# A change to a kernel

A Trainium2 kernel in Tile for eight cores. Each change is traced through the code before it is run; then its result is given, and at the end why.

## The inputs

From the reference program:

~~~python
D_MODEL = 1024
BATCH = 1
SEQ = 512
DEPTH = 2
BLOCK = 128
EPS = 1e-6
NEG = -1e30
MLA_HEADS = 8
MLA_Q_RANK = 256
MLA_KV_RANK = 128
MLA_NOPE = 64
MLA_ROPE = 32
MLA_V = 64
MLA_WIDTH = MLA_HEADS * MLA_V
ROPE_THETA = 10000.0
SWA_HEADS = 8
SWA_KV_HEADS = 2
SWA_GROUP = SWA_HEADS // SWA_KV_HEADS
SWA_HEAD_DIM = 64
SWA_WINDOW = 128
SWA_WIDTH = SWA_HEADS * SWA_HEAD_DIM
SWA_KV_WIDTH = SWA_KV_HEADS * SWA_HEAD_DIM
DIFF_HEADS = 4
DIFF_HEAD_DIM = 64
DIFF_WIDTH = DIFF_HEADS * 2 * DIFF_HEAD_DIM
REL_BUCKETS = 32
REL_MAX_DIST = 128
REL_HEADS = SWA_HEADS + DIFF_HEADS
N_BRANCH = 3
IN_SPLITS = (MLA_Q_RANK, MLA_KV_RANK, MLA_ROPE, MLA_WIDTH,
             SWA_WIDTH, SWA_KV_WIDTH, SWA_KV_WIDTH, SWA_WIDTH,
             DIFF_WIDTH, DIFF_WIDTH, DIFF_WIDTH, DIFF_WIDTH,
             N_BRANCH * D_MODEL)
IN_COLS = sum(IN_SPLITS)
kernel_name = "hybrid_mla_swa_diff_encoder"
_drawn_inputs = setup_float32
def setup_float32(seed: int = 0) -> dict:
    key = jax.random.key(0)
    ks = jax.random.split(key, 24)
    D, L = D_MODEL, DEPTH
    nrm = jax.random.normal
    f32 = jnp.float32
    return {
        "x": nrm(ks[0], (BATCH, SEQ, D), f32),
        "c": nrm(ks[1], (BATCH, D), f32),
        "w_ada": nrm(ks[2], (L, D, 3 * D), f32) * (0.5 * D ** -0.5),
        "b_ada": nrm(ks[3], (L, 3 * D), f32) * 0.01,
        "g_pre": 1.0 + 0.1 * nrm(ks[4], (L, D), f32),
        "g_post": 1.0 + 0.1 * nrm(ks[5], (L, D), f32),
        "w_in": nrm(ks[6], (L, D, IN_COLS), f32) * D ** -0.5,
        "g_q": 1.0 + 0.1 * nrm(ks[7], (L, MLA_Q_RANK), f32),
        "w_uq": nrm(ks[8], (L, MLA_Q_RANK, MLA_HEADS * (MLA_NOPE + MLA_ROPE)), f32) * MLA_Q_RANK ** -0.5,
        "g_kv": 1.0 + 0.1 * nrm(ks[9], (L, MLA_KV_RANK), f32),
        "w_ukv": nrm(ks[10], (L, MLA_KV_RANK, MLA_HEADS * (MLA_NOPE + MLA_V)), f32) * MLA_KV_RANK ** -0.5,
        "sink": nrm(ks[11], (L, SWA_HEADS), f32) * 0.5,
        "lam_q1": nrm(ks[12], (L, DIFF_HEAD_DIM), f32) * 0.1,
        "lam_k1": nrm(ks[13], (L, DIFF_HEAD_DIM), f32) * 0.1,
        "lam_q2": nrm(ks[14], (L, DIFF_HEAD_DIM), f32) * 0.1,
        "lam_k2": nrm(ks[15], (L, DIFF_HEAD_DIM), f32) * 0.1,
        "g_sub": 1.0 + 0.1 * nrm(ks[16], (L, 2 * DIFF_HEAD_DIM), f32),
        "w_o_mla": nrm(ks[17], (L, MLA_WIDTH, D), f32) * MLA_WIDTH ** -0.5,
        "w_o_swa": nrm(ks[18], (L, SWA_WIDTH, D), f32) * SWA_WIDTH ** -0.5,
        "w_o_diff": nrm(ks[19], (L, DIFF_WIDTH, D), f32) * DIFF_WIDTH ** -0.5,
        "w_out": nrm(ks[20], (L, D, D), f32) * D ** -0.5,
        "rel_bias": nrm(ks[21], (REL_BUCKETS, REL_HEADS), f32) * 0.5,
    }
def setup_float32(seed=0):
    import zlib
    import numpy as np
    out = dict(_drawn_inputs(seed))
    spreads = {}
    factors = {'b_ada': 3.018,
     'g_q': 8.0,
     'g_kv': 3.418,
     'sink': 32.763,
     'lam_q1': 3.156,
     'lam_k2': 13.18,
     'lam_q2': 2.846,
     'g_sub': 3.778,
     'rel_bias': 3.085}
    for name, (base, spread) in spreads.items():
        noise = np.random.default_rng([zlib.crc32(name.encode()), seed]).standard_normal(out[name].shape)
        drawn = base * np.exp(spread * noise) if base else spread * noise
        out[name] = __import__('jax').numpy.asarray(drawn.astype(out[name].dtype))
    for name, factor in factors.items():
        out[name] = (out[name] * factor).astype(out[name].dtype)
    return out
def setup_inputs():
    return {k: jnp.asarray(v).astype(jnp.bfloat16) for k, v in setup_float32(0).items()}
~~~

## The kernel

This version passes the check below. Parts that the changes do not touch are left out, as marked.

~~~python
import math
from contextlib import ExitStack
import ml_dtypes
import numpy as np
import concourse.bass as bass
from concourse import mybir
BF = mybir.dt.bfloat16
F32 = mybir.dt.float32
ACT = mybir.ActivationFunctionType
ALU = mybir.AluOpType
AX = mybir.AxisListType
D = 1024
S = 512
L = 2
EPS = 1e-6
# ... lines 16 to 18 left out
O_KB = 1440
O_ZB = 1696
O_QC = 2208
# ... lines 22 to 24 left out
O_G = 4256
GROUP = [list(range(8))]
# ... lines 27 to 46 left out
def _consts():
    bf = ml_dtypes.bfloat16
    ident = np.eye(128, dtype=np.float32).astype(bf)
    p = np.arange(128)
    pair = (p[:, None] % 64 == p[None, :] % 64).astype(np.float32)
# ... lines 52 to 65 left out
    sel = np.zeros((2, 128, 128), np.float32)
# ... lines 67 to 69 left out
def kernel(tc, ins, outs):
# ... lines 71 to 74 left out
    d_pair = nc.inline_tensor(c_pair, name="c_pair")
    d_tab = nc.inline_tensor(c_tab, name="c_tab")
    d_krtab = nc.inline_tensor(c_krtab, name="c_krtab")
# ... lines 78 to 80 left out
    pid = nc.sync.partition_id()
    half = pid % 2
    kvg = pid // 4
    dh = pid // 2
    pidv = nc.vector.partition_id()
    halfv = pidv % 2
    with ExitStack() as es:
        es.enter_context(tc.manual_schedule())
        wp = es.enter_context(tc.sbuf_pool(name="wp", bufs=1))
        tp = es.enter_context(tc.sbuf_pool(name="tp", bufs=1))
        ps_sc = es.enter_context(tc.psum_pool(name="ps_sc", bufs=2))
        ps_pj = es.enter_context(tc.psum_pool(name="ps_pj", bufs=2))
        ps_sm = es.enter_context(tc.psum_pool(name="ps_sm", bufs=2))
        def sc_tile():
            return ps_sc.tile([128, 2, 512], F32, name="sc")
        def pj_tile(shape=(128, 512)):
# ... lines 97 to 107 stand in the diff
        def wd(out, in_, depth=3):
            i = sd(out=out, in_=in_)
            if len(issued) >= depth:
# ... lines 111 to 121 stand in the diff
        for h in range(2):
# ... lines 123 to 130 stand in the diff
            f(out=t[:], in_=ins["w_ada"][l].rearrange("(p k) c -> p k c", k=8))
            wada[l] = t
        load_ada(0, sd)
        stg = wp.tile([88, 128], BF, name="stg")
        r0 = 0
        for n, m in (("b_ada", 24), ("g_pre", 8), ("g_post", 8), ("g_q", 2), ("g_kv", 1), ("g_sub", 1)):
# ... lines 137 to 165 stand in the diff
            wd(wo[0:64], ins["w_o_mla"][l].rearrange("(r p) c -> p r c", p=64))
            wd(wo[64:128], ins["w_o_swa"][l].rearrange("(r p) c -> p r c", p=64))
            wdf = wp.tile([128, 4, 128], BF, name=f"wod{l}", tag="wod")
            wd(wdf[:], ins["w_o_diff"][l].rearrange("(r p) c -> p r c", p=128))
            wt = wp.tile([128, 8, 1024], BF, name=f"wout{l}", tag="wout")
            s = ins["w_out"][l].rearrange("(k p) c -> p k c", p=128)
            for q in range(4):
                wd(wt[:, 2 * q:2 * q + 2, :], s[:, 2 * q:2 * q + 2, :])
            w["woms"], w["wod"], w["wout"] = wo, wdf, wt
        onehot = wp.tile([33, 2, 1024], BF, name="onehot")
        tabc = wp.tile([33, 2], BF, name="tabc")
# ... lines 177 to 184 stand in the diff
        A.activation(out=th[:], in_=cT[:], func=ACT.Tanh, scale=0.5)
        V.tensor_scalar(out=th[:], in0=th[:], scalar1=0.5, scalar2=0.5, op0=ALU.mult, op1=ALU.add)
        cact = wp.tile([128, 8], BF, name="c_act")
        V.tensor_tensor(out=cact[:], in0=th[:], in1=cT[:], op=ALU.mult)
        mhalf = wp.tile([128, 2], F32, name="mhalf")
        V.memset(mhalf[:], -0.5)
        def rsqrt(dst, ssq):
            pe = tp.tile([128, 1], F32, name="pe1", bufs=2)
            V.tensor_scalar(out=pe[:], in0=ssq, scalar1=EPS, scalar2=None, op0=ALU.add)
            P.tensor_tensor(out=dst, in0=pe[:], in1=mhalf[:, 0:1], op=ALU.pow)
# ... lines 195 to 202 left out
        def token_norm_T(xf):
            junk = tp.tile([128, 512], BF, name="junk")
            ssq = tp.tile([128, 1], F32, name="ssq", bufs=2)
            A.activation(out=junk[:], in_=xf[:], func=ACT.Square, scale=1.0 / 32, accum_out=ssq[:])
            r = pair_rsqrt(ssq)
            xr = tp.tile([128, 512], BF, name="xr")
            V.tensor_scalar(out=xr[:], in0=xf[:], scalar1=r[:], scalar2=None, op0=ALU.mult)
            pt = sm_tile([128, 4, 128], BF)
# ... lines 211 to 223 stand in the diff
            ps = sm_tile([128, 4], F32)
# ... lines 225 to 235 stand in the diff
            MOD[l] = (av, md)
        def gate_rows(l):
            av, md = MOD[l]
            gg = wp.tile([128, 8], BF, name=f"gg{l}")
            V.scalar_tensor_tensor(out=gg[:], in0=md[:, 16:24], scalar=0.25, in1=st[:, 64 + 8 * l:72 + 8 * l], op0=ALU.mult, op1=ALU.mult)
            ps = pj_tile()
            for k in range(8):
                h, j = divmod(k, 4)
                mm(ps[64 * h:64 * h + 64, 128 * j:128 * j + 128], lhsT=gg[:, k:k + 1].broadcast_to([128, 64]), rhs=ident[:], start=True, stop=True)
# ... lines 245 to 262 stand in the diff
            V.tensor_copy(tabb[:], tabc[:].unsqueeze(2).broadcast_to([33, 2, 128]))
            for v in range(2):
                for c in range(2):
                    ps = pj_tile()
# ... lines 267 to 276 left out
            rd(BS[:], 1, 383, 384)
        pst = sm_tile([128, 88], BF)
        T.transpose(pst[:], stg[:], ident[0:88, 0:88])
# ... lines 280 to 293 stand in the diff
        ropet = wp.tile([128, 512], F32, name="ropet")
        lt = wp.tile([1, 4, 128], BF, name="lamt")
        skt = wp.tile([1, 2], BF, name="skt")
# ... lines 297 to 306 left out
        def params():
# ... lines 308 to 321 left out
            for l in range(L):
# ... lines 323 to 327 left out
                for j in range(2):
                    g = st[:, 80 + 2 * l + j:81 + 2 * l + j]
                    for d0, d1, s0 in ((0, 96, 0), (96, 112, 80), (112, 128, 64)):
                        P.tensor_scalar(out=uqs[:, j, d0:d1], in0=wuq[:, l, j, s0:s0 + d1 - d0], scalar1=g, scalar2=None, op0=ALU.mult)
                ukvs = wp.tile([128, 128], BF, name=f"wukvs{l}")
                P.tensor_scalar(out=ukvs[:], in0=wukv[:, l, :], scalar1=st[:, 84 + l:85 + l], scalar2=None, op0=ALU.mult)
                W[l]["uq"], W[l]["ukv"] = uqs, ukvs
# ... lines 335 to 347 stand in the diff
                sq = tp.tile([128, 1], F32, name="lr_sq")
                jk = tp.tile([128, 256], BF, name="lr_jk")
                A.activation(out=jk[0:64, :], in_=ps[0:64, 0:256], func=ACT.Square, scale=1.0 / 16, accum_out=sq[0:64, :])
                A.activation(out=jk[64:128, 0:128], in_=ps[64:128, 0:128], func=ACT.Square, scale=math.sqrt(1.0 / 128), accum_out=sq[64:128, :])
                rr = tp.tile([128, 1], F32, name="lr_r")
                rsqrt(rr[:], sq[:])
# ... lines 354 to 394 stand in the diff
            def diff_scores(i):
                sc = sc_tile()
# ... lines 397 to 407 stand in the diff
                rd = tp.tile([128, 2], F32, name="rdd", bufs=2)
                V.reciprocal(rd[:], den[:, i, :])
                rl = tp.tile([128, 1], F32, name="rld", bufs=2)
                V.tensor_tensor(out=rl[:], in0=rd[:, 1:2], in1=w["nlam"], op=ALU.mult)
                A.activation(out=SB[:, i, 1, :], in_=SB[:, i, 1, :], func=ACT.Copy, scale=rl[:])
                a = tp.tile([128, 512], BF, name="ad", bufs=2)
                V.scalar_tensor_tensor(out=a[:], in0=SB[:, i, 0, :], scalar=rd[:, 0:1], in1=SB[:, i, 1, :], op0=ALU.mult, op1=ALU.add)
                return a
            def diff_T(i, a):
                pt = sm_tile([128, 4, 128], BF)
                for kt in range(4):
                    T.transpose(pt[:, kt, :], a[:, 128 * kt:128 * kt + 128], ident[:])
# ... lines 420 to 468 stand in the diff
            qTm = tp.tile([96, 512], BF, name="qTm")
# ... lines 470 to 489 stand in the diff
                for h in range(2):
                    b = 2 * h + u
                    lo, hi, o = band(b)
                    r = slice(64 * h, 64 * h + 64)
                    mm(sc[:, h, 0:128 * (hi - lo)], lhsT=q2[r, 128 * u:128 * u + 128], rhs=kT2[r, 128 * lo:128 * hi], start=True, stop=True)
                for h in range(2):
                    b = 2 * h + u
                    lo, hi, o = band(b)
# ... lines 498 to 556 stand in the diff
                    lo, hi, o = band(b)
                    for kt in range(lo, hi):
                        T.transpose(pt[:, n, :], pts[:, b, 128 * (kt - lo):128 * (kt - lo) + 128], ident[:])
# ... lines 560 to 596 stand in the diff
                mm(pc[:], lhsT=w["wod"][:, h, :], rhs=odG[:, 2 * h:2 * h + 2, :], start=(h == 0), stop=(h == 3))
# ... lines 598 to 610 stand in the diff
                    mm(pab[h][:, 0, 0:256], lhsT=w["woms"][0:64, r, :], rhs=oG[0:64, r, q], start=(r == 0), stop=(r == 7))
                    mm(pab[h][:, 1, 0:256], lhsT=w["woms"][64:128, r, :], rhs=oG[64:128, r, q], start=(r == 0), stop=(r == 7))
                V.scalar_tensor_tensor(out=ma[:, q], in0=gt[:, 0, q], scalar=1.0, in1=pab[h][:, 0, 0:256], op0=ALU.add, op1=ALU.mult)
# ... lines 614 to 621 stand in the diff
                    mm(py[64 * h:64 * h + 64, :], lhsT=mG[:, k, :], rhs=w["wout"][:, k, 512 * h:512 * h + 512], start=(k == 0), stop=(k == 7))
# ... lines 623 to 647 stand in the diff
        for k in range(8):
            h, j = divmod(k, 4)
            src = pt[:, j, 64 * h:64 * h + 64]
# ... lines 651 to 661 stand in the diff
~~~

## The check

Each version is built for the chip and then run in the instruction-level simulator with its race detector on. The run must end, and the outputs must be finite and agree with the reference within bounds. A version can fail by a data race, a semaphore race, a deadlock, NaN or inf, wrong values, a read of memory that it has not written, or a refusal by the build. The simulator fills memory that was never written with NaN and refuses most reads of bytes that still belong to an earlier tile. Tile gives a tile its slot at its first write; tiles of one tag take their slots in the order in which the code first writes them, while other ready work may be reordered; a deadlock over slots is found when the kernel is built.

## Change 1, to the kernel above

~~~diff
--- before.py
+++ after.py
@@ -97,11 +97,22 @@
             return ps_pj.tile(list(shape), F32, name="pj")
         def sm_tile(shape, dt):
             return ps_sm.tile(shape, dt, name="sm")
-        def gather(dst, src, pattern, kind="repeat"):
-            with tc.collective(replica_groups=GROUP, shared_outs=[dst], sems=1) as cc:
-                (recv,) = cc.sems
-                inc = cc.remote_dma_broadcast_einops(dst, src, remote_sem=recv, **{kind: pattern})
-                cc.wait_inc(recv, inc, acquire=[dst])
+        class Exchanges:
+            def __init__(self, dsts):
+                self.es = ExitStack()
+                self.cc = self.es.enter_context(tc.collective(replica_groups=GROUP, shared_outs=dsts, sems=len(dsts)))
+                self.left = list(self.cc.sems)
+            def send(self, dst, src, pattern, kind="repeat"):
+                sem = self.left.pop(0)
+                inc = self.cc.remote_dma_broadcast_einops(dst, src, remote_sem=sem, **{kind: pattern})
+                self.cc.wait_inc(sem, inc, acquire=[dst])
+            def close(self):
+                self.es.close()
+        T = nc.tensor
+        V = nc.vector
+        A = nc.scalar
+        P = nc.gpsimd
+        mm = T.matmul
         sd = nc.sync.dma_start
         sync_dep = mybir.DependencyInfo(mybir.DependencyClass.Sync, mybir.DependencyReason.DATA)
         issued = []
@@ -111,11 +122,8 @@
                 tc.add_manual_dep(i.ins, issued[-depth].ins.name, sync_dep, reason="pace")
             issued.append(i)
             return i
-        T = nc.tensor
-        V = nc.vector
-        A = nc.scalar
-        P = nc.gpsimd
-        mm = T.matmul
+        def hold(i, after):
+            tc.add_manual_dep(i.ins, after.ins.name, sync_dep, reason="pace")
         cT = wp.tile([128, 8], BF, name="cT")
         A.dma_start(out=cT[:], in_=ins["c"][0, :].rearrange("(p k) -> p k", p=128))
         x_bf = wp.tile([128, 512], BF, name="x_bf")
@@ -123,8 +131,13 @@
             sd(out=x_bf[64 * h:64 * h + 64, :], in_=ins["x"][0, :, 512 * h:512 * h + 512])
         ident = wp.tile([128, 128], BF, name="ident")
         A.dma_start(out=ident[:], in_=d_ident[:, :])
+        warm = wp.tile([1, 2], F32, name="warm")
+        V.memset(warm[:], 0.0)
+        A.activation(out=warm[:], in_=warm[:], func=ACT.Exp)
         pair = wp.tile([128, 128], F32, name="pair")
-        A.dma_start(out=pair[:], in_=d_pair[:, :])
+        for h in range(2):
+            r = slice(64 * h, 64 * h + 64)
+            V.tensor_copy(pair[r, :].rearrange("p (a b) -> p a b", a=2), ident[r, r].unsqueeze(1).broadcast_to([64, 2, 64]))
         wada = [None, None]
         def load_ada(l, f):
             t = wp.tile([128, 8, 384], BF, name=f"wada{l}", tag="wada")
@@ -137,29 +150,34 @@
             sd(out=stg[r0:r0 + 2 * m, :], in_=ins[n].rearrange("l (j p) -> (l j) p", p=128))
             r0 += 2 * m
         W = [dict() for _ in range(L)]
-        def win(l, name, offs, n, extra=None):
+        def win(l, name, offs, n, after=None):
             t = wp.tile([128, 8, n * len(offs) if isinstance(offs, list) else n], BF, name=f"w{name}{l}", tag="wg" if name == "g" else f"w{name}{l}")
             src = ins["w_in"][l]
             for i, off in enumerate(offs if isinstance(offs, list) else [offs]):
-                wd(t[:, :, n * i:n * i + n], src[:, bass.ds(off, n)].rearrange("(k p) c -> p k c", p=128))
+                d = wd(t[:, :, n * i:n * i + n], src[:, bass.ds(off, n)].rearrange("(k p) c -> p k c", p=128))
+                if after is not None:
+                    hold(d, after)
             W[l][name] = t
-        def load_lr(l):
+        def load_lr1(l):
             t = wp.tile([128, 8, 672], BF, name=f"wlr{l}")
-            src = ins["w_in"][l]
-            wd(t[:, :, 0:416], src[:, 0:416].rearrange("(k p) c -> p k c", p=128))
-            wd(t[:, :, 416:672], src[:, O_KB:O_KB + 256].rearrange("(k p) c -> p k c", p=128))
+            wd(t[:, :, 0:416], ins["w_in"][l][:, 0:416].rearrange("(k p) c -> p k c", p=128))
             W[l]["lr"] = t
+        def load_lr2(l, after=None):
+            i = wd(W[l]["lr"][:, :, 416:672], ins["w_in"][l][:, O_KB:O_KB + 256].rearrange("(k p) c -> p k c", p=128))
+            if after is not None:
+                hold(i, after)
         def load_a(l):
             win(l, "kc", O_KC + dh * 128, 128)
-            load_lr(l)
+            load_lr1(l)
+            load_lr2(l)
             win(l, "qc", O_QC + dh * 128, 128)
             win(l, "vc", O_VC + dh * 128, 128)
         def load_b(l):
             win(l, "z", [O_ZA + pid * 64, O_ZB + pid * 64], 64)
             win(l, "qb", O_QB + pid * 64, 64)
             win(l, "zc", O_ZC + dh * 128, 128)
-        def load_g(l):
-            win(l, "g", [O_G + b * 1024 + pid * 128 for b in range(3)], 128)
+        def load_g(l, after=None):
+            win(l, "g", [O_G + b * 1024 + pid * 128 for b in range(3)], 128, after)
         def load_o(l):
             w = W[l]
             wo = wp.tile([128, 8, 128], BF, name=f"woms{l}", tag="woms")
@@ -177,8 +195,10 @@
         V.memset(tabc[:], NEG)
         onesb = wp.tile([1, 128], F32, name="onesb")
         V.memset(onesb[:], 1.0)
-        mm4 = wp.tile([128, L, 4], F32, name="modm")
-        V.memset(mm4[:], 0.0)
+        xs = wp.tile([128, 260], F32, name="xs")
+        V.memset(xs[:, 256:260], 0.0)
+        mm1 = wp.tile([128, 4], F32, name="mm1")
+        V.memset(mm1[:], 0.0)
         lrb = wp.tile([128, 512], BF, name="lrb")
         V.memset(lrb[:], 0.0)
         th = wp.tile([128, 8], F32, name="c_th")
@@ -211,13 +231,23 @@
             for j in range(4):
                 T.transpose(pt[:, j, :], xr[:, 128 * j:128 * j + 128], ident[:])
             return pt
+        xrG = wp.tile([128, 8, 260], F32, name="xrG", tag="t8a")
+        mg1 = wp.tile([128, 8, 4], F32, name="mg1")
+        hT1 = wp.tile([128, 2, 8, 4, 64], BF, name="hT1")
+        def dests(l):
+            lrG = wp.tile([128, 8, 6, 64], BF, name=f"lrG{l}", tag="lrG")
+            odG = wp.tile([128, 8, 256], BF, name=f"odG{l}", tag="odG")
+            oG = wp.tile([128, 8, 512], BF, name=f"oG{l}", tag="oG")
+            mG = wp.tile([128, 8, 64], BF, name=f"mG{l}", tag="mG")
+            return lrG, odG, oG, mG
+        def opened(l, before, after):
+            t = dests(l)
+            lrG, odG, oG, mG = t
+            return t, Exchanges(before[:1] + [lrG[:]] + before[1:] + [odG[:], oG[64:128], oG[0:64], mG[:]] + after)
+        dst0, xc0 = opened(0, [xrG[:], mg1[:]], [hT1[:, 0], hT1[:, 1]])
         pt0 = token_norm_T(x_bf)
-        xrT = wp.tile([128, 8, 64], BF, name="xrT")
         for h in range(2):
-            V.tensor_copy(xrT[:, 4 * h:4 * h + 4, :], pt0[:, :, 64 * h:64 * h + 64])
-        xrG = wp.tile([128, 8, 8, 64], BF, name="xrG", tag="t8a")
-        gather(xrG[:].rearrange("p r k t -> p r (k t)"), xrT[:].rearrange("p k t -> p (k t)"), "R p f -> S p R f")
-        mg = wp.tile([128, L, 8, 4], F32, name="modg")
+            V.tensor_copy(xs[:, 128 * h:128 * h + 128].bitcast(BF).rearrange("p (j t) -> p j t", j=4), pt0[:, :, 64 * h:64 * h + 64])
         st = wp.tile([128, 88], F32, name="stT")
         MOD = [None, None]
         def ada(l):
@@ -225,11 +255,17 @@
             for j in range(3):
                 for k in range(8):
                     mm(ps[:, j:j + 1], lhsT=wada[l][:, k, 128 * j:128 * j + 128], rhs=cact[:, k:k + 1], start=(k == 0), stop=(k == 7))
-            V.tensor_copy(mm4[:, l, 0:3], ps[:, 0:3])
-            gather(mg[:, l], mm4[:, l, :], "R p f -> S p R f")
+            if l == 0:
+                last = V.tensor_copy(xs[:, 256:259], ps[:, 0:3])
+                xc0.send(xrG[:], xs[:], "R p f -> S p R f")
+            else:
+                last = V.tensor_copy(mm1[:, 0:3], ps[:, 0:3])
+                xc0.send(mg1[:], mm1[:], "R p f -> S p R f")
+            return last
         def mod(l):
             md = wp.tile([128, 24], F32, name=f"mod{l}")
-            V.tensor_tensor(out=md[:].rearrange("p (r j) -> p r j", j=3), in0=mg[:, l, :, 0:3],
+            src = xrG[:, :, 256:260] if l == 0 else mg1[:]
+            V.tensor_tensor(out=md[:].rearrange("p (r j) -> p r j", j=3), in0=src[:, :, 0:3],
                             in1=st[:, 24 * l:24 * l + 24].rearrange("p (r j) -> p r j", j=3), op=ALU.add)
             av = wp.tile([128, 8], F32, name=f"av{l}")
             V.scalar_tensor_tensor(out=av[:], in0=md[:, 8:16], scalar=1.0, in1=st[:, 48 + 8 * l:56 + 8 * l], op0=ALU.add, op1=ALU.mult)
@@ -245,18 +281,19 @@
             G = wp.tile([128, 512], F32, name=f"G{l}")
             A.copy(G[:], ps[:])
             W[l]["G"] = G
-        ada(0)
         win(0, "kc", O_KC + dh * 128, 128)
-        load_lr(0)
+        load_lr1(0)
+        last = ada(0)
+        load_lr2(0, after=last)
+        win(0, "qc", O_QC + dh * 128, 128)
+        krt = wp.tile([128, 64], F32, name="krt")
+        sd(out=krt[64:128, :], in_=d_krtab[bass.ds(pid * 64, 64), :])
         sd(out=onehot[:], in_=d_oh[:, :, :])
         sd(out=tabc[0:32, 0:1], in_=ins["rel_bias"][:, bass.ds(dh + 8, 1)])
         sd(out=tabc[0:32, 1:2], in_=ins["rel_bias"][:, bass.ds(pid, 1)])
-        win(0, "qc", O_QC + dh * 128, 128)
-        krt = wp.tile([128, 64], F32, name="krt")
-        sd(out=krt[64:128, :], in_=d_krtab[bass.ds(pid * 64, 64), :])
         win(0, "vc", O_VC + dh * 128, 128)
         tabb = wp.tile([33, 2, 128], BF, name="tabb")
-        bv = wp.tile([128, 2, 1024], BF, name="bv", tag="oG")
+        bv = wp.tile([128, 2, 1024], BF, name="bv", tag="wg")
         BS = wp.tile([128, 384], BF, name="B_swa")
         BD = wp.tile([128, 2, 512], BF, name="BD")
         def bias_rows():
@@ -280,14 +317,15 @@
         V.tensor_copy(st[:], pst[:])
         mod(0)
         av, md = MOD[0]
-        hT0 = wp.tile([128, 8, 8, 64], BF, name="hT0", tag="t8b")
+        hT0 = wp.tile([128, 2, 8, 4, 64], BF, name="hT0")
         for k in range(8):
-            if k in (1, 3, 5):
-                A.activation(out=hT0[:, :, k, :], in_=xrG[:, :, k, :], func=ACT.Identity, scale=av[:, k:k + 1], bias=md[:, k:k + 1])
+            dst, src = hT0[:, k // 4, :, k % 4, :], xrG[:, :, 32 * k:32 * k + 32].bitcast(BF)
+            if k in (1, 4, 6):
+                A.activation(out=dst, in_=src, func=ACT.Identity, scale=av[:, k:k + 1], bias=md[:, k:k + 1])
             else:
-                V.tensor_scalar(out=hT0[:, :, k, :], in0=xrG[:, :, k, :], scalar1=av[:, k:k + 1], scalar2=md[:, k:k + 1], op0=ALU.mult, op1=ALU.add)
+                V.tensor_scalar(out=dst, in0=src, scalar1=av[:, k:k + 1], scalar2=md[:, k:k + 1], op0=ALU.mult, op1=ALU.add)
         hOwn0 = wp.tile([128, 8, 64], BF, name="hOwn0")
-        V.tensor_copy(hOwn0[:].unsqueeze(1), hT0[:, bass.ds(pidv, 1), :, :])
+        V.tensor_copy(hOwn0[:].rearrange("p (a k) t -> p a k t", a=2).unsqueeze(2), hT0[:, :, bass.ds(pidv, 1), :, :])
         wuq = wp.tile([128, L, 2, 96], BF, name="wuq")
         wukv = wp.tile([128, L, 128], BF, name="wukv")
         sel = wp.tile([128, 128], BF, name="sel")
@@ -335,13 +373,15 @@
         def band(b):
             lo, hi = max(0, b - 1), min(4, b + 2)
             return lo, hi, lo - (b - 1)
-        def layer(l, hT, hOwn, xf):
+        def layer(l, hT, hOwn, xf, dst, xc):
             w = W[l]
+            lrG, odG, oG, mG = dst
             first, last = l == 0, l == L - 1
+            def hs(k, lo=0, hi=8):
+                return hT[:, k // 4, lo:hi, k % 4, :]
             kTd = tp.tile([128, 512], BF, name="kTd")
-            psl = [None]
             def do_lr():
-                ps = psl[0] = pj_tile()
+                ps = pj_tile()
                 for k in range(8):
                     mm(ps[0:64, 0:256], lhsT=hOwn[:, k, :], rhs=w["lr"][:, k, 0:256], start=(k == 0), stop=(k == 7))
                     mm(ps[64:128, 0:416], lhsT=hOwn[:, k, :], rhs=w["lr"][:, k, 256:672], start=(k == 0), stop=(k == 7))
@@ -354,41 +394,35 @@
                 ka = tp.tile([128, 32], F32, name="kr_a")
                 kb = tp.tile([128, 32], F32, name="kr_b")
                 hi = slice(64, 128)
+                A.copy(lrb[hi, 128:384], ps[hi, 160:416])
                 V.tensor_tensor(out=ka[hi, :], in0=ps[hi, 128:160], in1=krt[hi, 0:32], op=ALU.mult)
                 V.tensor_tensor(out=kb[hi, 0:16], in0=ps[hi, 144:160], in1=krt[hi, 32:48], op=ALU.mult)
                 V.tensor_tensor(out=kb[hi, 16:32], in0=ps[hi, 128:144], in1=krt[hi, 48:64], op=ALU.mult)
                 V.tensor_tensor(out=lrb[hi, 448:480], in0=ka[hi, :], in1=kb[hi, :], op=ALU.add)
-                A.copy(lrb[hi, 128:384], ps[hi, 160:416])
                 V.tensor_scalar(out=lrb[0:64, 0:256], in0=ps[0:64, 0:256], scalar1=rr[0:64, :], scalar2=None, op0=ALU.mult)
                 V.tensor_scalar(out=lrb[hi, 0:128], in0=ps[hi, 0:128], scalar1=rr[hi, :], scalar2=None, op0=ALU.mult)
             def do_kc():
                 ps = pj_tile()
                 for k in range(8):
-                    mm(ps[:], lhsT=w["kc"][:, k, :], rhs=hT[:, :, k, :], start=(k == 0), stop=(k == 7))
+                    mm(ps[:], lhsT=w["kc"][:, k, :], rhs=hs(k), start=(k == 0), stop=(k == 7))
                 A.copy(kTd[:], ps[:])
+            hH = tp.tile([128, 2, 4, 4, 64], BF, name="hH")
+            def half_copy():
+                V.tensor_copy(hH[:], hT[:, :, bass.ds(halfv * 4, 4), :, :])
             if first:
+                half_copy()
                 do_kc()
                 do_lr()
             else:
                 do_lr()
+                half_copy()
                 do_kc()
-            hH = tp.tile([128, 4, 8, 64], BF, name="hH")
-            V.tensor_copy(hH[:], hT[:, bass.ds(halfv * 4, 4), :, :])
             ps = pj_tile()
             for k in range(8):
-                mm(ps[:, 0:256], lhsT=w["qc"][:, k, :], rhs=hH[:, :, k, :], start=(k == 0), stop=(k == 7))
+                mm(ps[:, 0:256], lhsT=w["qc"][:, k, :], rhs=hH[:, k // 4, :, k % 4, :], start=(k == 0), stop=(k == 7))
             qTd = tp.tile([128, 256], BF, name="qTd")
             A.activation(out=qTd[:], in_=ps[:, 0:256], func=ACT.Copy, scale=0.125)
-            pt = sm_tile([128, 6, 64], BF)
-            for j in range(2):
-                T.transpose(pt[:, 2 * j:2 * j + 2, :].rearrange("p s t -> p (s t)"), lrb[:, 128 * j:128 * j + 128], ident[:])
-            for j in range(2, 4):
-                T.transpose(pt[:, 2 + j, :], lrb[64:128, 128 * j:128 * j + 128], ident[64:128, 64:128])
-            lrT = tp.tile([128, 6, 64], BF, name="lrT")
-            V.tensor_copy(lrT[:], pt[:])
-            lrG = wp.tile([128, 8, 6, 64], BF, name=f"lrG{l}", tag="lrG")
-            gather(lrG[:].rearrange("p r s t -> p r (s t)"), lrT[:].rearrange("p s t -> p (s t)"), "R p f -> S p R f")
-            SB = tp.tile([128, 2, 2, 512], F32, name="SBd")
+            SB = tp.tile([128, 2, 2, 512], F32, name="SBd", tag="SB")
             mxd = tp.tile([128, 2, 2], F32, name="mxd")
             nmd = tp.tile([128, 2, 2], F32, name="nmd")
             den = tp.tile([128, 2, 2], F32, name="dend")
@@ -397,11 +431,13 @@
                 for c in range(2):
                     r = slice(64 * c, 64 * c + 64)
                     mm(sc[:, c, :], lhsT=qTd[r, 128 * i:128 * i + 128], rhs=kTd[r, :], start=True, stop=True)
+                return sc
+            def diff_exp(i, sc):
                 for c in range(2):
                     V.tensor_tensor_reduce(out=SB[:, i, c, :], in0=sc[:, c, :], in1=BD[:, i, :], scale=1.0, scalar=-3.0e38,
                                            op0=ALU.add, op1=ALU.max, accum_out=mxd[:, i, c:c + 1])
                 V.tensor_scalar(out=nmd[:, i, :], in0=mxd[:, i, :], scalar1=-1.0, scalar2=None, op0=ALU.mult)
-                for c in range(2):
+                for c in (1, 0):
                     A.activation(out=SB[:, i, c, :], in_=SB[:, i, c, :], func=ACT.Exp, bias=nmd[:, i, c:c + 1], accum_out=den[:, i, c:c + 1])
             ATs = [None, None]
             def diff_combine(i):
@@ -420,49 +456,55 @@
                 at = tp.tile([128, 4, 128], BF, name="adT", bufs=2)
                 A.copy(at[:], pt[:])
                 ATs[i] = at
-            diff_scores(0)
+            sc = diff_scores(0)
+            pt = sm_tile([128, 6, 64], BF)
+            for j in range(2):
+                T.transpose(pt[:, 2 * j:2 * j + 2, :].rearrange("p s t -> p (s t)"), lrb[:, 128 * j:128 * j + 128], ident[:])
+            for j in range(2, 4):
+                T.transpose(pt[:, 2 + j, :], lrb[64:128, 128 * j:128 * j + 128], ident[64:128, 64:128])
+            lrT = tp.tile([128, 6, 64], BF, name="lrT", bufs=2)
+            V.tensor_copy(lrT[:], pt[:])
+            xc.send(lrG[:].rearrange("p r s t -> p r (s t)"), lrT[:].rearrange("p s t -> p (s t)"), "R p f -> S p R f")
+            diff_exp(0, sc)
+            if first:
+                params()
             ps = pj_tile()
             for i in range(4):
                 for k in range(8):
                     for h in range(2):
-                        mm(ps[64 * h:64 * h + 64, 128 * i:128 * i + 128], lhsT=hT[:, 2 * i + h, k, :], rhs=w["vc"][:, k, :], start=(k == 0), stop=(k == 7))
+                        mm(ps[64 * h:64 * h + 64, 128 * i:128 * i + 128], lhsT=hT[:, k // 4, 2 * i + h, k % 4, :], rhs=w["vc"][:, k, :],
+                           start=(k == 0), stop=(k == 7))
+            sc = diff_scores(1)
+            a0 = diff_combine(0)
             vd = tp.tile([128, 4, 128], BF, name="vd")
-            V.tensor_copy(vd[:], ps[:].rearrange("p (i c) -> p i c", i=4))
-            if first:
-                params()
-            diff_scores(1)
-            a0 = diff_combine(0)
+            A.copy(vd[:], ps[:].rearrange("p (i c) -> p i c", i=4))
+            diff_exp(1, sc)
             ps = pj_tile()
             for k in range(8):
-                mm(ps[:], lhsT=w["z"][:, k, :], rhs=hT[:, :, k, :], start=(k == 0), stop=(k == 7))
+                mm(ps[:], lhsT=w["z"][:, k, :], rhs=hs(k), start=(k == 0), stop=(k == 7))
+            diff_T(0, a0)
             szT = tp.tile([128, 512], BF, name="szT")
-            t = tp.tile([128, 512], F32, name="zt")
+            t = tp.tile([128, 512], F32, name="zt", tag="f2a")
             A.activation(out=t[:], in_=ps[:], func=ACT.Tanh, scale=0.5)
             V.scalar_tensor_tensor(out=szT[:], in0=t[:], scalar=1.0, in1=ps[:], op0=ALU.add, op1=ALU.mult)
-            diff_T(0, a0)
             a1 = diff_combine(1)
             ps = pj_tile()
             for k in range(8):
                 for h in range(2):
-                    mm(ps[64 * h:64 * h + 64, 0:256], lhsT=w["qb"][:, k, :], rhs=hT[:, 4 * h:4 * h + 4, k, :], start=(k == 0), stop=(k == 7))
+                    mm(ps[64 * h:64 * h + 64, 0:256], lhsT=w["qb"][:, k, :], rhs=hs(k, 4 * h, 4 * h + 4), start=(k == 0), stop=(k == 7))
             q2 = tp.tile([128, 256], BF, name="q2")
             V.tensor_scalar(out=q2[:], in0=ps[:, 0:256], scalar1=0.125, scalar2=None, op0=ALU.mult)
-            diff_T(1, a1)
+            ps = pj_tile()
+            for k in range(8):
+                mm(ps[:, 0:256], lhsT=w["zc"][:, k, :], rhs=hH[:, k // 4, :, k % 4, :], start=(k == 0), stop=(k == 7))
+            t2 = tp.tile([128, 256], F32, name="zt2")
+            A.activation(out=t2[:], in_=ps[:, 0:256], func=ACT.Tanh, scale=0.5)
+            szc = tp.tile([128, 256], F32, name="szc")
+            V.scalar_tensor_tensor(out=szc[:], in0=t2[:], scalar=1.0, in1=ps[:, 0:256], op0=ALU.add, op1=ALU.mult)
             ps = pj_tile()
             mm(ps[:], lhsT=sel[:], rhs=lrG[:, :, 3, :], start=True, stop=True)
             kT2 = tp.tile([128, 512], BF, name="kT2")
             A.copy(kT2[:], ps[:])
-            ps = pj_tile()
-            for i in range(4):
-                for h in range(2):
-                    r = slice(64 * h, 64 * h + 64)
-                    mm(ps[r, 64 * i:64 * i + 64], lhsT=lrG[:, 2 * i + h, 4, :], rhs=sel[:, 0:64], start=True, stop=True)
-            for i in range(4):
-                for h in range(2):
-                    r = slice(64 * h, 64 * h + 64)
-                    mm(ps[r, 256 + 64 * i:320 + 64 * i], lhsT=lrG[:, 2 * i + h, 1, :], rhs=w["ukv"][:, 64:128], start=True, stop=True)
-            vsm = tp.tile([128, 8, 64], BF, name="vsm")
-            A.copy(vsm[:].rearrange("p i c -> p (i c)"), ps[:])
             ps = pj_tile()
             for j in range(2):
                 mm(ps[:], lhsT=w["uq"][:, j, :], rhs=lrG[:, :, 2 * j, :], start=(j == 0), stop=(j == 1))
@@ -470,20 +512,14 @@
             rt = tp.tile([96, 512], BF, name="rope_t")
             V.tensor_tensor(out=qTm[0:96, :], in0=ps[0:96, :], in1=ropet[0:96, :], op=ALU.mult)
             V.tensor_tensor(out=rt[64:96, :], in0=ps[96:128, :], in1=ropet[96:128, :], op=ALU.mult)
-            V.tensor_tensor(out=qTm[64:96, :], in0=qTm[64:96, :], in1=rt[64:96, :], op=ALU.add)
+            diff_T(1, a1)
             ps = pj_tile()
             mm(ps[0:64, :], lhsT=w["ukv"][:, 0:64], rhs=lrG[:, :, 1, :], start=True, stop=True)
             kTm = tp.tile([96, 512], BF, name="kTm")
             A.copy(kTm[0:64, :], ps[0:64, :])
             P.tensor_copy(kTm[64:96, :].rearrange("p (r t) -> p r t", r=8), lrG[64:96, :, 5, :])
-            ps = pj_tile()
-            for k in range(8):
-                mm(ps[:, 0:256], lhsT=w["zc"][:, k, :], rhs=hH[:, :, k, :], start=(k == 0), stop=(k == 7))
-            t2 = tp.tile([128, 256], F32, name="zt2")
-            A.activation(out=t2[:], in_=ps[:, 0:256], func=ACT.Tanh, scale=0.5)
-            szc = tp.tile([128, 256], F32, name="szc")
-            V.scalar_tensor_tensor(out=szc[:], in0=t2[:], scalar=1.0, in1=ps[:, 0:256], op0=ALU.add, op1=ALU.mult)
-            SBs = tp.tile([128, 4, 384], F32, name="SBs")
+            P.tensor_tensor(out=qTm[64:96, :], in0=qTm[64:96, :], in1=rt[64:96, :], op=ALU.add)
+            SBs = tp.tile([128, 4, 384], F32, name="SBs", tag="SB")
             mxs = tp.tile([128, 4], F32, name="mxs")
             for u in range(2):
                 sc = sc_tile()
@@ -498,59 +534,66 @@
                     n = 128 * (hi - lo)
                     V.tensor_tensor_reduce(out=SBs[:, b, 0:n], in0=sc[:, h, 0:n], in1=BS[:, 128 * o:128 * o + n], scale=1.0, scalar=-3.0e38,
                                            op0=ALU.add, op1=ALU.max, accum_out=mxs[:, b:b + 1])
+            ps = pj_tile()
+            for i in range(4):
+                for c, slot, rhs in ((0, 4, sel[:, 0:64]), (256, 1, w["ukv"][:, 64:128])):
+                    for h in range(2):
+                        mm(ps[64 * h:64 * h + 64, c + 64 * i:c + 64 * i + 64], lhsT=lrG[:, 2 * i + h, slot, :], rhs=rhs, start=True, stop=True)
+            vsm = tp.tile([128, 8, 64], BF, name="vsm")
+            A.copy(vsm[:].rearrange("p i c -> p (i c)"), ps[:])
             nms = tp.tile([128, 4], F32, name="nms")
             V.tensor_scalar(out=nms[:], in0=mxs[:], scalar1=w["sink"], scalar2=-1.0, op0=ALU.max, op1=ALU.mult)
             dens = tp.tile([128, 4], F32, name="dens")
             es_ = tp.tile([128, 4], F32, name="es")
             pts = tp.tile([128, 4, 384], BF, name="pts")
-            A.activation(out=es_[:], in_=nms[:], func=ACT.Exp, bias=w["sink"])
-            for b in (0, 2, 1, 3):
+            for b in range(4):
                 lo, hi, o = band(b)
                 n = 128 * (hi - lo)
                 A.activation(out=pts[:, b, 0:n], in_=SBs[:, b, 0:n], func=ACT.Exp, bias=nms[:, b:b + 1], accum_out=dens[:, b:b + 1])
+            A.activation(out=es_[:], in_=nms[:], func=ACT.Exp, bias=w["sink"])
             odn = tp.tile([128, 2, 128], BF, name="odn")
+            pod = sm_tile([128, 2, 128], F32)
             for i in range(2):
-                po = sm_tile([128, 128], F32)
                 for kt in range(4):
-                    mm(po[:], lhsT=ATs[i][:, kt, :], rhs=vd[:, kt, :], start=(kt == 0), stop=(kt == 3))
-                jk = tp.tile([128, 128], BF, name="od_j", bufs=2)
-                sq = tp.tile([128, 1], F32, name="od_sq", bufs=2)
-                A.activation(out=jk[:], in_=po[:], func=ACT.Square, scale=math.sqrt(1.0 / 128), accum_out=sq[:])
-                rr = tp.tile([128, 1], F32, name="od_r", bufs=2)
-                rsqrt(rr[:], sq[:])
-                V.tensor_scalar(out=odn[:, i, :], in0=po[:], scalar1=rr[:], scalar2=None, op0=ALU.mult)
+                    mm(pod[:, i, :], lhsT=ATs[i][:, kt, :], rhs=vd[:, kt, :], start=(kt == 0), stop=(kt == 3))
             msc = 96.0 ** -0.5
             nmm = tp.tile([128, 4], F32, name="nmm")
             denm = tp.tile([128, 4], F32, name="denm")
             ptm = tp.tile([128, 4, 512], BF, name="ptm")
+            scm = []
             for b2 in range(2):
                 sc = sc_tile()
                 for i in range(2):
                     b = 2 * b2 + i
                     mm(sc[:, i, :], lhsT=qTm[:, 128 * b:128 * b + 128], rhs=kTm[:], start=True, stop=True)
+                scm.append(sc)
+            osq = tp.tile([128, 2], F32, name="od_sq")
+            for i in range(2):
+                jk = tp.tile([128, 128], BF, name="od_j", bufs=2)
+                A.activation(out=jk[:], in_=pod[:, i, :], func=ACT.Square, scale=math.sqrt(1.0 / 128), accum_out=osq[:, i:i + 1])
+            oe = tp.tile([128, 2], F32, name="od_e")
+            V.tensor_scalar(out=oe[:], in0=osq[:], scalar1=EPS, scalar2=None, op0=ALU.add)
+            orr = tp.tile([128, 2], F32, name="od_r")
+            P.tensor_tensor(out=orr[:], in0=oe[:], in1=mhalf[:], op=ALU.pow)
+            for b2 in range(2):
                 nm_ = tp.tile([128, 2], F32, name="nm_raw", bufs=2)
-                V.tensor_reduce(out=nm_[:], in_=sc[:], axis=AX.X, op=ALU.max, negate=True)
+                V.tensor_reduce(out=nm_[:], in_=scm[b2][:], axis=AX.X, op=ALU.max, negate=True)
                 V.tensor_scalar(out=nmm[:, 2 * b2:2 * b2 + 2], in0=nm_[:], scalar1=msc, scalar2=None, op0=ALU.mult)
+                if b2 == 0:
+                    for i in range(2):
+                        V.tensor_scalar(out=odn[:, i, :], in0=pod[:, i, :], scalar1=orr[:, i:i + 1], scalar2=None, op0=ALU.mult)
                 for i in range(2):
                     b = 2 * b2 + i
-                    A.activation(out=ptm[:, b, :], in_=sc[:, i, :], func=ACT.Exp, scale=msc, bias=nmm[:, b:b + 1], accum_out=denm[:, b:b + 1])
-            pt = sm_tile([128, 2, 128], BF)
-            for i in range(2):
-                T.transpose(pt[:, i, :], odn[:, i, :], ident[:])
-            odT = tp.tile([128, 256], BF, name="odT")
-            V.scalar_tensor_tensor(out=odT[:], in0=pt[:].rearrange("p b q -> p (b q)"), scalar=w["gsub"][:], in1=szc[:], op0=ALU.mult, op1=ALU.mult)
-            odG = wp.tile([128, 8, 256], BF, name=f"odG{l}", tag="odG")
-            gather(odG[:], odT[:], "R p f -> S p R f")
+                    A.activation(out=ptm[:, b, :], in_=scm[b2][:, i, :], func=ACT.Exp, scale=msc, bias=nmm[:, b:b + 1], accum_out=denm[:, b:b + 1])
             gt = tp.tile([128, 3, 512], BF, name="gt")
             def gate(b):
                 ps = pj_tile()
                 for k in range(8):
-                    mm(ps[:], lhsT=w["g"][:, k, 128 * b:128 * b + 128], rhs=hT[:, :, k, :], start=(k == 0), stop=(k == 7))
+                    mm(ps[:], lhsT=w["g"][:, k, 128 * b:128 * b + 128], rhs=hs(k), start=(k == 0), stop=(k == 7))
                 A.activation(out=gt[:, b, :], in_=ps[:], func=ACT.Tanh, scale=0.5)
             gate(2)
-            oms = tp.tile([128, 4, 128], BF, name="oms")
-            po = sc_tile()
-            for b2 in range(2):
+            po = pj_tile()
+            def swa_T(b2):
                 pt = sm_tile([128, 5, 128], BF)
                 n = 0
                 for b in (2 * b2, 2 * b2 + 1):
@@ -560,37 +603,67 @@
                         n += 1
                 at = tp.tile([128, 5, 128], BF, name="psT", bufs=2)
                 (V.tensor_copy if b2 else A.copy)(at[:], pt[:])
+                return at
+            def swa_pv(b2, at):
                 n = 0
                 for b in (2 * b2, 2 * b2 + 1):
                     lo, hi, o = band(b)
                     for kt in range(lo, hi):
-                        mm(po[:, 0, 64 * b:64 * b + 64], lhsT=at[:, n, :], rhs=vsm[:, kt, :], start=(kt == lo), stop=(kt == hi - 1))
+                        mm(po[:, 64 * b:64 * b + 64], lhsT=at[:, n, :], rhs=vsm[:, kt, :], start=(kt == lo), stop=(kt == hi - 1))
                         n += 1
+            at0 = swa_T(0)
+            at1 = swa_T(1)
             V.tensor_tensor(out=dens[:], in0=dens[:], in1=es_[:], op=ALU.add)
             rcs = tp.tile([128, 4], F32, name="rcs")
             V.reciprocal(rcs[:], dens[:])
-            V.tensor_tensor(out=oms[:, :, 64:128], in0=po[:, 0, 0:256].rearrange("p (b c) -> p b c", b=4),
+            swa_pv(0, at0)
+            swa_pv(1, at1)
+            oms = tp.tile([128, 4, 128], BF, name="oms")
+            V.tensor_tensor(out=oms[:, :, 64:128], in0=po[:, 0:256].rearrange("p (b c) -> p b c", b=4),
                             in1=rcs[:].unsqueeze(2).broadcast_to([128, 4, 64]), op=ALU.mult)
+            pt = sm_tile([128, 2, 128], BF)
+            for i in range(2):
+                T.transpose(pt[:, i, :], odn[:, i, :], ident[:])
+            odT = tp.tile([128, 256], BF, name="odT", bufs=2)
+            V.scalar_tensor_tensor(out=odT[:], in0=pt[:].rearrange("p b q -> p (b q)"), scalar=w["gsub"][:], in1=szc[:], op0=ALU.mult, op1=ALU.mult)
+            xc.send(odG[:], odT[:], "R p f -> S p R f")
+            oT = tp.tile([128, 512], BF, name="oT", bufs=2)
+            def o_out(h):
+                r = slice(64 * h, 64 * h + 64)
+                pt = sm_tile([128, 4, 128], BF)
+                for b in range(4):
+                    T.transpose(pt[r, b, :], oms[:, b, r], ident[:])
+                V.tensor_tensor(out=oT[r, :], in0=pt[r].rearrange("p b q -> p (b q)"), in1=szT[r, :], op=ALU.mult)
+                xc.send(oG[r], oT[r, :], "R p f -> S p R f")
+            gate(0)
+            o_out(1)
             rcm = tp.tile([128, 4], F32, name="rcm")
             V.reciprocal(rcm[:], denm[:])
-            for b in range(4):
+            po = pj_tile()
+            def mla_T(b):
                 pt = sm_tile([128, 4, 128], BF)
                 for kt in range(4):
                     T.transpose(pt[:, kt, :], ptm[:, b, 128 * kt:128 * kt + 128], ident[:])
                 at = tp.tile([128, 4, 128], BF, name="pmT", bufs=2)
                 (V.tensor_copy if b % 2 else A.copy)(at[:], pt[:])
+                return at
+            def mla_pv(b, at):
                 for kt in range(4):
-                    mm(po[:, 1, 64 * b:64 * b + 64], lhsT=at[:, kt, :], rhs=vsm[:, 4 + kt, :], start=(kt == 0), stop=(kt == 3))
-            V.tensor_tensor(out=oms[:, :, 0:64], in0=po[:, 1, 0:256].rearrange("p (b c) -> p b c", b=4),
+                    mm(po[:, 64 * b:64 * b + 64], lhsT=at[:, kt, :], rhs=vsm[:, 4 + kt, :], start=(kt == 0), stop=(kt == 3))
+            at0 = mla_T(0)
+            at1 = mla_T(1)
+            mla_pv(0, at0)
+            at0 = mla_T(2)
+            mla_pv(1, at1)
+            at1 = mla_T(3)
+            mla_pv(2, at0)
+            mla_pv(3, at1)
+            V.tensor_tensor(out=oms[:, :, 0:64], in0=po[:, 0:256].rearrange("p (b c) -> p b c", b=4),
                             in1=rcm[:].unsqueeze(2).broadcast_to([128, 4, 64]), op=ALU.mult)
-            pt = sm_tile([128, 4, 128], BF)
-            for b in range(4):
-                T.transpose(pt[:, b, :], oms[:, b, :], ident[:])
-            oT = tp.tile([128, 512], BF, name="oT")
-            V.tensor_tensor(out=oT[:], in0=pt[:].rearrange("p b q -> p (b q)"), in1=szT[:], op=ALU.mult)
-            oG = wp.tile([128, 8, 512], BF, name=f"oG{l}", tag="oG")
-            gather(oG[:], oT[:], "R p f -> S p R f")
-            gate(0)
+            if first:
+                ada(1)
+                mod(1)
+            o_out(0)
             gate(1)
             pc = pj_tile()
             for h in range(4):
@@ -598,13 +671,11 @@
             mc = tp.tile([128, 512], F32, name="mc")
             V.scalar_tensor_tensor(out=mc[:], in0=gt[:, 2, :], scalar=1.0, in1=pc[:], op0=ALU.add, op1=ALU.mult)
             if first:
-                ada(1)
-                mod(1)
                 gate_rows(1)
             pab = [sc_tile(), sc_tile()]
-            mT = tp.tile([128, 8, 64], BF, name="mT")
-            ma = tp.tile([128, 512], F32, name="ma")
-            mb = tp.tile([128, 512], F32, name="mb")
+            mT = tp.tile([128, 8, 64], BF, name="mT", bufs=2)
+            ma = tp.tile([128, 512], F32, name="ma", tag="f2a")
+            mb = tp.tile([128, 512], F32, name="mb", tag="f2b")
             for h in range(2):
                 q = slice(256 * h, 256 * h + 256)
                 for r in range(8):
@@ -614,8 +685,7 @@
                 P.tensor_tensor(out=mc[:, q], in0=mc[:, q], in1=ma[:, q], op=ALU.add)
                 V.scalar_tensor_tensor(out=mb[:, q], in0=gt[:, 1, q], scalar=1.0, in1=pab[h][:, 1, 0:256], op0=ALU.add, op1=ALU.mult)
                 V.tensor_tensor(out=mT[:, 4 * h:4 * h + 4, :].rearrange("p s t -> p (s t)"), in0=mb[:, q], in1=mc[:, q], op=ALU.add)
-            mG = wp.tile([128, 8, 64], BF, name=f"mG{l}", tag="mG")
-            gather(mG[:], mT[:], "R p S t -> S p R t", kind="rearrange")
+            xc.send(mG[:], mT[:], "R p S t -> S p R t", kind="rearrange")
             py = pj_tile()
             for k in range(8):
                 for h in range(2):
@@ -623,25 +693,23 @@
             junk = tp.tile([128, 512], BF, name="junk")
             ssq = tp.tile([128, 1], F32, name="ssq", bufs=2)
             A.activation(out=junk[:], in_=py[:], func=ACT.Square, scale=1.0 / 128, accum_out=ssq[:])
+            u = tp.tile([128, 512], F32, name="u", tag="f2b")
+            V.tensor_tensor(out=u[:], in0=py[:], in1=w["G"][:], op=ALU.mult)
             r = pair_rsqrt(ssq)
-            yt = tp.tile([128, 512], F32, name="yt")
-            V.scalar_tensor_tensor(out=yt[:], in0=py[:], scalar=r[:], in1=w["G"][:], op0=ALU.mult, op1=ALU.mult)
-            xn = wp.tile([128, 512], BF if last else F32, name=f"xf{l + 1}")
-            V.tensor_tensor(out=xn[:], in0=yt[:], in1=xf[:], op=ALU.add)
-            return xn
+            return u, r
         bias_rows()
         bias_read()
         load_small()
         load_b(0)
+        load_ada(1, wd)
         load_g(0)
         load_o(0)
-        load_ada(1, wd)
         load_a(1)
         load_b(1)
-        load_g(1)
-        load_o(1)
         gate_rows(0)
-        x1 = layer(0, hT0, hOwn0, x_bf)
+        u, r = layer(0, hT0, hOwn0, x_bf, dst0, xc0)
+        x1 = wp.tile([128, 512], F32, name="x1")
+        V.scalar_tensor_tensor(out=x1[:], in0=u[:], scalar=r[:], in1=x_bf[:], op0=ALU.mult, op1=ALU.add)
         av, md = MOD[1]
         pt = token_norm_T(x1)
         hOwn1 = wp.tile([128, 8, 64], BF, name="hOwn1")
@@ -651,11 +719,22 @@
             if k % 2 == 0:
                 V.tensor_scalar(out=hOwn1[:, k, :], in0=src, scalar1=av[:, k:k + 1], scalar2=md[:, k:k + 1], op0=ALU.mult, op1=ALU.add)
             else:
-                A.activation(out=hOwn1[:, k, :], in_=src, func=ACT.Identity, scale=av[:, k:k + 1], bias=md[:, k:k + 1])
-        hT1 = wp.tile([128, 8, 8, 64], BF, name="hT1", tag="t8a")
-        gather(hT1[:].rearrange("p r k t -> p r (k t)"), hOwn1[:].rearrange("p k t -> p (k t)"), "R p f -> S p R f")
-        x2 = layer(1, hT1, hOwn1, x1)
-        xG = wp.tile([128, 8, 512], BF, name="xG", tag="t8b")
-        gather(xG[:], x2[:], "R p f -> S p R f")
-        for h in range(2):
-            sd(out=out[0, :, 512 * h:512 * h + 512].rearrange("(r t) c -> t r c", t=64), in_=xG[64 * h:64 * h + 64])
+                last = A.activation(out=hOwn1[:, k, :], in_=src, func=ACT.Identity, scale=av[:, k:k + 1], bias=md[:, k:k + 1])
+            if j == 3:
+                xc0.send(hT1[:, h].rearrange("p r k t -> p r (k t)"), hOwn1[:, 4 * h:4 * h + 4, :].rearrange("p k t -> p (k t)"), "R p f -> S p R f")
+        xc0.close()
+        xG = wp.tile([128, 2, 8, 256], BF, name="xG", tag="t8a")
+        dst1, xc1 = opened(1, [], [xG[:, 0], xG[:, 1]])
+        load_g(1, last)
+        load_o(1)
+        u, r = layer(1, hT1, hOwn1, x1, dst1, xc1)
+        x2 = wp.tile([128, 2, 256], BF, name="x2")
+        for c in range(2):
+            q = slice(256 * c, 256 * c + 256)
+            V.scalar_tensor_tensor(out=x2[:, c, :], in0=u[:, q], scalar=r[:], in1=x1[:, q], op0=ALU.mult, op1=ALU.add)
+            xc1.send(xG[:, c], x2[:, c, :], "R p f -> S p R f")
+        for c in range(2):
+            for h in range(2):
+                (sd, A.dma_start)[h](out=out[0, :, 512 * h + 256 * c:512 * h + 256 * c + 256].rearrange("(r t) c -> t r c", t=64),
+                                     in_=xG[64 * h:64 * h + 64, c])
+        xc1.close()
~~~

### Trace

1. Hunks in order.
   - `gather` becomes `Exchanges`: one collective per layer, one semaphore per destination, popped by `send`.
   - Engine aliases move up. `hold` adds a manual dependency, `warm` is new, and `pair` is built from `ident`.
   - `load_lr` splits in two. `win` and `load_g` take `after`.
   - `xs [128,260]` F32 replaces `xrT` and part of `mm4`. `mm1`, `mg1` and `dests` are new, and `hT1` moves up without its tag.
   - `ada`/`mod` read the new buffers. `bv` moves from tag "oG" to "wg".
   - `hT` becomes [p, 2, 8, 4, 64], and `hOwn0`, `hH` and `hs` follow it.
   - The layer is reordered: score and exp split, `vd` on ScalarE, tags "SB", "f2a", "f2b", `pod`, `scm`, `po` in pj, `o_out` in halves, `ada(1)` earlier, `u` and `r` returned.
   - The tail sends `hT1` and `xG` in halves. `load_g(1)` and `load_o(1)` move behind layer 0.

2. Does the semaphore list run out, or do two sends share one? `opened(0, [xrG[:], mg1[:]], [hT1[:, 0], hT1[:, 1]])` gives xrG, lrG, mg1, odG, oG high, oG low, mG and two hT1 halves: 9.
   - Sends in layer 0 run xrG, lrG, odG, oG[64:128], mg1, oG[0:64], mG, hT1 0, hT1 1: also 9.
   - Layer 1 has `before` empty, so 1+4+2 = 7 destinations. Its sends are lrG, odG, two oG, mG and two xG: 7.
   - mg1's place in the list differs from its send position, but `self.left.pop(0)` hands a fresh semaphore to the send and its own `wait_inc`, and every core pops in the same order. Within one `Exchanges` no semaphore serves two sends.

3. Could a source be overwritten while its send runs? `lrT`, `odT`, `oT` and `mT` all have `bufs=2`, one tile per layer. `xs`, `mm1`, `hOwn1` and `x2` are each written once. `oT[0:64]` is written after `oT[64:128]` is sent, on other partitions. In `hOwn1`, blocks 4..7 are written after blocks 0..3 are sent. Disjoint bytes throughout.

4. Packing of `xs`. Half h writes F32 columns 128h..128h+127, viewed as 256 bf16 = 4 × 64.
   - Block k = 4h+j begins at bf16 64k, which is F32 column 32k, matching `xrG[:, :, 32 * k:32 * k + 32].bitcast(BF)`: k=0 reads 0..31, k=5 reads 160..191, k=7 reads 224..255.
   - `V.memset(xs[:, 256:260], 0.0)` fills column 259, which the ada copy leaves alone. `mm1` is likewise cleared.
   - `mod(0)` takes `xrG[:, :, 256:260]` then `[:, :, 0:3]`; `mod(1)` takes `mg1`, filled by the send inside `ada(1)` just above it. Nothing unwritten is sent or read.

5. Layout of `hT`. Writes go to `hT0[:, k // 4, :, k % 4, :]`, an [128, 8, 64] view, and `hs(k)` reads the same one.
   - `hOwn0`: both sides are [128,2,1,4,64] after `unsqueeze(2)`.
   - `hH` [128,2,4,4,64] matches `hT[:, :, bass.ds(halfv * 4, 4), :, :]`, whose last two dims merge.
   - Query read: `hH[:, k // 4, :, k % 4, :]` gives 256 columns. For qb, `hs(k, 4h, 4h+4)` gives 256. For vc, `hT[:, k // 4, 2i+h, k % 4, :]` gives 64.
   - hT1 half h is filled from `hOwn1[:, 4h:4h+4]`, the same order. Shapes agree.

6. `pair`: rows 64h..64h+63 receive `ident[r, r]` repeated over two 64-column groups, which is p % 64 == q % 64, the formula for the old constant. `ident` arrives by an earlier DMA and the copy waits for it.

7. Slots with one buffer.
   - "wg": bv, then g0, then g1. `bias_rows()` precedes `load_g(0)`, and `load_g(1, last)` comes after all of layer 0's gates. bv is 4096 bytes in a 6144-byte slot.
   - "t8a": xrG (8320 B) is last read by the hT0 loop; xG appears after `xc0.close()`.
   - lrG, odG, oG, mG of layer 1 are named after the last layer-0 reader, so their slots can be freed before use.
   - "SB": SBs is first written after `a1 = diff_combine(1)` has read SBd; layer 1's SBd follows layer 0's exps.
   - "f2a": zt is read for szT before ma. "f2b": mb feeds mT before u, and u is consumed by x1 before layer 1.
   - Does first-write order ever oppose need order? None of these tags shows it.

8. PSUM. sc 2×2, pj 2 and sm 2 banks make 8.
   - The swa `po` in pj is first written in `swa_pv(0)`, after gate(2) has its tile; oms reads it before gate(0)'s later need can block. The MLA `po` has no pj tile between its first write and its read.
   - `scm` holds both sc slots until its exps, and `pab` comes much later.
   - `pod` holds one sm slot until odn. No sm tile is requested until `swa_T`, which stands after odn.
   - pmT: at0 for block 2 follows `mla_pv(0, at0)`, and at1 for block 3 follows `mla_pv(1, at1)`. No slot cycle appears.

9. Accumulation flags. The Trainium skill's PSUM page says a first matmul clears bits over its bank and quadrants without clearing data. `pod`, swa `po` and MLA `po` run each group to its stop before the next starts in the same quadrants. The interleaved `vsm` matmuls are all start and stop. Partial sums survive.

10. `o_out(1)` transposes `oms[:, b, 64:128]` into `pt[64:128, b, :]`: 64 output partitions starting at 64, a legal column tile. Only `pt[r]` is read, so the unwritten half of the tile stays unread. oG[64:128] carries swa and meets `woms[64:128]`; gating uses `szT[r]`, whose order is ZA then ZB. Correct pairing.

11. Engine legality. The qTm add moved to GpSimd has only SBUF operands, starting at partition 64. `orr` uses [128,2] of `mhalf`, all SBUF. `A.copy` reading `ps` in `do_lr` and `u` reading `py` beside the Square share banks with another engine; Tile serializes same-bank accesses of two engines. Legal and ordered.

12. Could the new holds close a cycle? `load_lr2(0, after=last)` waits for the `xs` copy in `ada(0)`, which needs wada0, queued earlier on sync, and cact. `load_g(1, last)` waits for the k=7 activation, which needs layer 0 and mod(1), whose wada1 load precedes them. `mod(1)` stalls VectorE for mg1 before `o_out(0)`, yet every core issues the mg1 send first. Acyclic.

13. Values at the end: u = py·G, then u·r + x, the same product as before. Output columns 512h+256c come from `xG[64h:64h+64, c]`. `params()` still precedes `diff_combine`, `sel`, `uq` and `ukv`; its body is left out. SBUF: hT1 adds about 8 KiB and double buffers about 3.3 KiB, against about 10 KiB saved by the shared tags. Growth is small; the total cannot be formed.

14. No fault was found on any schedule. The riskiest new access is a peer writing oG1 or xG while the slot's earlier reader is unfinished. It is closed by `opened(1, ...)`, with those slots' layer-0 readers ahead of it and the destinations listed in `shared_outs`. Behaviour of a collective held open this long remains the uncertainty. The forecast is a pass.

Verdict before the run: it passes the check (chance of passing: 82 in 100).

### Result

The version passed the check.

## Why change 1 passed

A near version deadlocked:

~~~text
concourse.bass_interp.DeadlockException: Deadlock detected!
Tile bv_227 (needed by I-258, InstTensorCopy from kernel.py::306) is waiting for a slot of tag 'oG' of pool 'wp' (bufs=1); all of that tag's slots are held by oG0_160.
Tile pj_263 (needed by I-264, InstMatmult from kernel.py::305) is waiting for a slot of tag 'pj' (without tag= or offset=, a tile's tag is its name) of pool 'ps_pj' (bufs=2); all of that tag's slots are held by pj_256, pj_259.
If the tiles on a line above must be live at the same time, raise bufs= for their tag or give some of them another tag.
[cut]
~~~

From that version to this one (the hunks that bear on the fault; 6 others are left out):

~~~diff
--- before.py
+++ after.py
@@ -294,5 +294,5 @@
         win(0, "vc", O_VC + dh * 128, 128)
         tabb = wp.tile([33, 2, 128], BF, name="tabb")
-        bv = wp.tile([128, 2, 1024], BF, name="bv", tag="oG")
+        bv = wp.tile([128, 2, 1024], BF, name="bv", tag="wg")
         BS = wp.tile([128, 384], BF, name="B_swa")
         BD = wp.tile([128, 2, 512], BF, name="BD")
~~~

The riskiest place is the slot of `bv`. `opened(0, ...)` runs before `bias_rows()` and names oG0 in `shared_outs`. In the near version `bv` had `tag="oG"`, and that tag has one slot in `wp`. The message says the slot is held by oG0_160 while bv_227 waits.

oG0 is sent only in `o_out`, after scores that read `BD`, and the bias rows go through `bv`. So `bv` could not be written until oG0 gave up the slot, and oG0 could not be finished until `bv` had been written. The pj line is a consequence: the copy of PSUM into `bv` is blocked, so pj_256 and pj_259 stay held and pj_263 waits.

This version uses `tag="wg"`. That slot's order is bv, g0, g1: `bias_rows()` and `bias_read()` precede `load_g(0)`, no wg tile is in `shared_outs`, and bv's 4096 bytes fit the 6144-byte slot.

In the kernel before the change `bv` also used "oG", but oG0 was created inside the layer, after the bias work, and its `gather` opened its collective there. Deciding rule, from the message: one tag with `bufs=1` holds one live tile. That opening the collective makes oG0 take its slot is likely, inferred from the message rather than printed code. The other six hunks are not printed; the line above the diff sets them apart as not bearing on the fault.

The trace in hindsight. Step 7 decided it: "bv, then g0, then g1" names the order that keeps the slot free. It gave no reason why "oG" would fail; that an opened collective can hold its destinations early is missing there and in step 14, which names a different riskiest access.

Step 3 is false in "are each written once": `mm1[:, 0:3]` and `xs[:, 256:259]` are written twice, by memset and then by the ada copy, both before the send, so its conclusion stands.

Step 13's `params()` and part of the bias order in step 7 rest on left-out bodies; the closing rule in step 14 was assumed. The pass settles, for the simulator, the doubt about a collective held open this long. Behaviour on a chip: not run.

To carry over. When several exchanges are merged into one collective opened early, check every tag of its `shared_outs` tiles for another tile that must be written and read after the opening but before those destinations are finished; with `bufs=1`, give such a tile another tag or raise `bufs=` for the tag.
